# Two attention-recurrence layers, a local-attention and S5 block, feed-forward stages

A Trainium2 kernel in Tile, and a series of changes to it. Each change is traced through the code, then its result is given.

The kernel unrolls two attention layers with their feed-forward stages and a third block of local attention, an S5 scan and a squared-ReLU feed-forward. TensorE multiplies operands split into a high and a low F32R part: `mm3` adds three products per term into PSUM banks, and `WChunk` loads weights into `wraw` tiles whose split parts go to `whi` and `wlo` slots. Activations are kept in `xg` as high and low planes, which `xs` hands to the projections. ScalarE and VectorE evacuate banks, apply gates and norms, and GpSimd takes some elementwise work; Python generators such as `s5` are advanced between projections so that their instructions interleave. Slots per tag and the recorded reads and writes of each tile order the engines.

## The inputs

The reference program's inputs, by name, type and shape:

~~~text
x: float32 [1, 512, 1024]
positions: int32 [1, 512]
w_in: float32 [2, 1024, 6144]
da_lambda: float32 [2, 4, 64]
da_norm: float32 [2, 512]
hg_lb_logits: float32 [2, 2, 512]
hg_norm: float32 [2, 512]
w_a: float32 [2, 512, 1024]
w_b: float32 [2, 512, 1024]
w_o: float32 [2, 1024, 1024]
attn_norm: float32 [2, 1024]
ffn_norm: float32 [2, 1024]
w_gate: float32 [2, 1024, 2816]
w_up: float32 [2, 1024, 2816]
w_down: float32 [2, 2816, 1024]
final_norm: float32 [1024]
norm_mix_pre_2: float32 [1, 1024]
norm_mix_post_2: float32 [1, 1024]
norm_mlp_pre_2: float32 [1, 1024]
norm_mlp_post_2: float32 [1, 1024]
w_in_2: float32 [1, 1024, 3328]
rel_bias_2: float32 [32, 8]
sinks_2: float32 [1, 8]
lam_re_2: float32 [1, 32, 64]
lam_im_2: float32 [1, 32, 64]
log_dt_2: float32 [1, 32]
b_re_2: float32 [1, 32, 64, 16]
b_im_2: float32 [1, 32, 64, 16]
c_re_2: float32 [1, 32, 16, 64]
c_im_2: float32 [1, 32, 16, 64]
d_skip_2: float32 [1, 512]
w_glu_2: float32 [1, 512, 512]
w_attn_branch_2: float32 [1, 512, 1024]
w_ssm_branch_2: float32 [1, 512, 1024]
w_out_2: float32 [1, 1024, 1024]
w_ff_in_2: float32 [1, 1024, 4096]
w_ff_out_2: float32 [1, 4096, 1024]
~~~

## The kernel

This version passes the check below. Parts that the changes do not touch are left out, as marked.

~~~python
from contextlib import ExitStack
from itertools import chain
import math
import numpy as np
import concourse.bass as bass
import concourse.tile as tile
from concourse import mybir
from concourse._compat import with_exitstack
F32 = mybir.dt.float32
F32R = mybir.dt.float32r
I32 = mybir.dt.int32
U8 = mybir.dt.uint8
AF = mybir.ActivationFunctionType
ALU = mybir.AluOpType
AX = mybir.AxisListType
PSUM = bass.MemoryType.PSUM
D = 1024
S = 512
FH = 2816
EPS = 1e-6
LAM_INIT = [0.8 - 0.6 * math.exp(-0.3 * l) for l in range(2)]
LEVELS = [1, 2, 4, 8, 16, 32, 64]
NEG = -1e30
PARAM_ROWS = (("attn_norm", 16), ("ffn_norm", 16), ("final_norm", 8), ("norm_mix_pre_2", 8), ("norm_mix_post_2", 8),
              ("norm_mlp_pre_2", 8), ("da_norm", 8), ("hg_norm", 8), ("hg_lb_logits", 16))
WARM = 4
RIGHT_PAD = 992
MAGIC = 12582912.0
TWO_PI = 2.0 * math.pi
PI_LO = 3.1415925
def _cw():
    a = np.float32(int(TWO_PI * 256) / 256.0)
    r = TWO_PI - float(a)
    b = np.float32(int(r * 2 ** 20) / 2.0 ** 20)
    c = np.float32(r - float(b))
    return float(a), float(b), float(c)
CW = _cw()
# ... lines 38 to 58 left out
def model_kernel(ctx: ExitStack, tc: tile.TileContext, I, O, dbg=None):
    nc = tc.nc
    V, A, P, PE = nc.vector, nc.scalar, nc.gpsimd, nc.tensor
    def pool(stack, name, bufs=1, **kw):
        if "space" not in kw:
            kw["reuse_waits"] = "tile"
        return stack.enter_context(tc.tile_pool(name=name, bufs=bufs, **kw))
    cpool = pool(ctx, "const")
    def pad(p, nbytes):
        p.tile([128, nbytes // 4], F32, name="pad")
# ... lines 69 to 75 left out
    def right_tile(stack, name, shape, dt, tname=None):
        pad(pool(stack, name + "_pad", side="right"), RIGHT_PAD)
        return pool(stack, name, side="right").tile(shape, dt, name=tname or name)
    def mm_ps():
        return mmp.tile([128, 512], F32, name="mm", tag="mm", bufs=3)
    def at_ps():
        return atp.tile([128, 512], F32, name="at", tag="at", bufs=2)
    def hg_ps():
        return atp.tile([128, 512], F32, name="hg", tag="hg", bufs=1)
    def tp_ps():
        return atp.tile([128, 512], F32, name="tp", tag="tp", bufs=1)
    def mi_ps():
        return atp.tile([128, 512], F32, name="mi", tag="mi", bufs=1)
    def stile(shape, tag, dt=F32, bufs=2):
        return sm.tile(shape, dt, name=tag, tag=tag, bufs=bufs)
    def mark(label):
        if dbg is not None and "_marks" in dbg:
            dbg["_marks"].append((label, int(nc.cur_bb.bb.instructions[-1].name.split("-")[1])))
    def dump(name, ap):
        if dbg is not None and name in dbg:
            nc.gpsimd.dma_start(out=dbg[name], in_=ap)
    ident = cpool.tile([128, 128], F32, name="ident")
    prow0 = cpool.tile([8, 128], F32, name="prow0")
    P.dma_start(out=prow0, in_=I["attn_norm"][0].rearrange("(a b) -> a b", b=128))
    A.dma_start(out=ident, in_=I["ident"])
    cf = cpool.tile([128, 128 + 4], F32, name="cf")
# ... lines 102 to 105 left out
    cm = cpool.tile([128, len(LEVELS), 128], U8, name="cm")
    ones = cpool.tile([128, 128], F32R, name="ones")
    V.tensor_scalar(out=ones, in0=ident, scalar1=0.0, scalar2=1.0, op0=ALU.mult, op1=ALU.add)
    inv1024 = cpool.tile([128, 1], F32, name="inv1024")
    V.memset(inv1024, 1.0 / 1024)
    mhalf = cpool.tile([128, 8], F32, name="mhalf")
    V.memset(mhalf, -0.5)
    eps2 = cpool.tile([128, 8], F32, name="eps2")
    V.memset(eps2[:, 0:4], EPS * EPS)
    V.memset(eps2[:, 4:8], EPS)
    fgs = cpool.tile([128, 8], F32, name="fgs")
    pad(cpool, 112)
    ecol = cpool.tile([128, 32], F32, name="ecol")
    V.memset(ecol, math.e)
    prow = cpool.tile([128, 128], F32, name="prow")
    V.memset(prow, 0.0)
    rows = {}
    def load_params(t0):
        nc.sync.dma_start(out=cf, in_=I["cf"])
        r0 = 0
        for name, n in PARAM_ROWS:
            ap = I[name]
            nc.sync.dma_start(out=prow[r0:r0 + n, :], in_=bass.AP(ap.tensor, ap.offset, [[128, n], [1, 128]]))
            rows[name] = r0
            r0 += n
        lamt = t0.tile([128, 8, 64], F32, name="hks", tag="hks", bufs=1)
        da = I["da_lambda"]
        nc.sync.dma_start(out=lamt, in_=bass.AP(da.tensor, da.offset, [[0, 128], [64, 8], [1, 64]]))
        cmt = []
        for a, n, tag in ((0, 4, "hKT"), (4, 3, "hW1")):
            t = t0.tile([128, n, 128], I32, name=tag, tag=tag, bufs=1)
            nc.sync.dma_start(out=t, in_=I["cm"][:, a * 128:(a + n) * 128].rearrange("p (a b) -> p a b", b=128))
            cmt.append((a, n, t))
        return lamt, cmt
    pcol = cpool.tile([128, 128], F32, name="pcol")
    xg = xgp.tile([128, 8, 2, S], F32R, name="xg")
    xd = dp.tile([128, 8, S], F32, name="xd", tag="xd", bufs=1)
    cur = {}
    def x_load(stack):
        cur["xp"] = pool(stack, "xres")
        cur["x"] = cur["xp"].tile([128, 8, S], F32, name="xT")
        for m in range(8):
            nc.sync.dma_start(out=cur["x"][:, m, :], in_=xd[:, m, :])
    def x_store(m, src=None):
        A.dma_start(out=xd[:, m, :], in_=cur["x"][:, m, :] if src is None else src)
    def xs(k):
        return xg[:, k, 0, :], xg[:, k, 1, :]
    def col(name, i):
        return pcol[:, rows[name] + i:rows[name] + i + 1]
    def wsplit(raw, keep=None):
        n = raw.shape[1]
        p, nb = (wp, 6) if keep is None else (keep, 8)
        hi = p.tile([128, 512], F32R, name="whi", tag="whi", bufs=nb)
        lo = p.tile([128, 512], F32R, name="wlo", tag="wlo", bufs=nb)
# ... lines 160 to 162 left out
    class WChunk:
        def __init__(self, W, k0, kn, c0, cn, loader=None, keep=None):
            self.raw = wp.tile([128, 1024], F32, name="wraw", tag="wraw", bufs=4)
# ... lines 166 to 171 left out
        def __call__(self, k, m):
# ... lines 173 to 177 left out
            return tuple(t[:, o:o + m.stop - m.start] for t in self.parts[q])
    def mm3(ps, ah, al, bh, bl, first, last):
        PE.matmul(out=ps, lhsT=ah, rhs=bh, start=first, stop=False)
        PE.matmul(out=ps, lhsT=ah, rhs=bl, start=False, stop=False)
        PE.matmul(out=ps, lhsT=al, rhs=bh, start=False, stop=last)
    def stack_split(src, dst):
        keys = dst.shape[1] == 4
        for c in range(2):
            own, other = slice(c * 64, c * 64 + 64), slice(64 - c * 64, 128 - c * 64)
            A.activation(out=dst[own, c, :], in_=src[own, :], func=AF.Copy)
            if keys:
                A.activation(out=dst[other, c, :], in_=src[own, :], func=AF.Copy)
                P.memset(dst[other, 2 + c, :].bitcast(F32), 0.0)
            V.tensor_tensor(out=dst[own, 2 + c, :] if keys else dst[other, c, :], in0=src[own, :], in1=dst[own, c, :],
                            op=ALU.subtract)
    def mm_stacked(pss, q, k):
        for c in range(2):
            PE.matmul(out=pss[c], lhsT=q[:, c, :], rhs=k[:, c, :], start=True, stop=False)
            PE.matmul(out=pss[c], lhsT=q[:, c, :], rhs=k[:, 2 + c, :], start=False, stop=True)
    def projA(W, c0, nm, xsf, K=8, kbase=0, loader=None, hooks=None):
        pss = [mm_ps() for _ in range(nm)]
        kc = 8 // nm
# ... lines 200 to 210 left out
        return pss
    def projA3(specs, xsf, hooks=None):
        banks = [mm_ps(), mm_ps(), mm_ps(), at_ps(), at_ps(), hg_ps()]
        pss = [banks[0:2], [banks[2], banks[5]], banks[3:5]]
# ... lines 215 to 226 left out
    def rstd_cols(cps):
# ... lines 228 to 232 left out
        return r
    def bcast_cols(r, tag="bc"):
        n = r.shape[1]
        bp = mi_ps()[:, :n * 128]
# ... lines 237 to 242 left out
    def sum_cols(parts, invn):
        cps = mi_ps()
        n = parts[0].shape[1] // 128
        sum_into(cps[:, 0:n], parts, invn)
        return cps[:, 0:n]
    def sum_into(cps, parts, invn):
        for j in range(cps.shape[1]):
            for i, ss in enumerate(parts):
                PE.matmul(out=cps[:, j:j + 1], lhsT=ss[:, j * 128:(j + 1) * 128], rhs=invn, start=i == 0,
                          stop=i == len(parts) - 1)
    class Norm:
        def __init__(self, pre=None, p=None):
            self.pre, self.n = pre, 0
            self.ss = (p or sm).tile([128, 512], F32, name="ss", tag="ss", bufs=1)
        def on(self, m, x):
# ... lines 258 to 260 left out
            else:
                sq = cur["xp"].tile([128, 512], F32, name="sq", tag="sq", bufs=2)
# ... lines 263 to 265 left out
        def finish(self):
            self.cols = rstd_cols(sum_cols([self.ss], inv1024))
            yield
            self.bc = bcast_cols(self.cols)
            yield
    def split_gain(m, x, g):
        A.activation(out=xg[:, m, 0, :], in_=x, func=AF.Copy, scale=g)
        V.scalar_tensor_tensor(out=xg[:, m, 1, :], in0=x, scalar=g, in1=xg[:, m, 0, :], op0=ALU.mult, op1=ALU.subtract)
    class FirstNorm:
        def start(self, ah, va, vb, Win):
            self.xt = [ah.tile([128, 4, 512], F32, name="H4", tag="H4", bufs=2) for _ in range(2)]
            self.xm = [va[:, m, :] for m in range(4)] + [vb[:, m, :] for m in range(4)]
            self.ah, pre = ah, {}
            for q in range(4):
                nc.sync.dma_start(out=self.xt[q // 2][:, :, q % 2 * 256:q % 2 * 256 + 256],
                                  in_=I["x"][0, :, q * 256:q * 256 + 256].rearrange("(t p) c -> p t c", p=128))
                if q % 2 == 0:
                    pre[q] = WChunk(Win, q, 2, 1024, 512)
            wm = ah.tile([128, 512], F32, name="e", tag="e", bufs=3)
            V.memset(wm, 0.0)
            A.activation(out=wm[0:1, 0:1], in_=mhalf[0:1, 0:1], func=AF.Copy)
            gps = mi_ps()
            for _ in range(WARM):
                PE.matmul(out=gps[:, 0:256], lhsT=wm[:, 128:256], rhs=wm[:, 256:512], start=True, stop=True)
            PE.transpose(gps[:, 0:8], prow0, ident[0:8, 0:8])
            self.g0 = stile([128, 8], "g0", bufs=1)
            V.tensor_copy(out=self.g0, in_=gps[:, 0:8])
            for m in range(4):
                self.tile(m)
                if m % 2:
                    pre[0](m // 2, slice(0, 512))
            return pre
        def tile(self, m):
            tp = (at_ps, hg_ps, tp_ps, mi_ps)[m % 4]()
            for t in range(4):
                PE.transpose(tp[:, t * 128:(t + 1) * 128], self.xt[m // 4][:, t, m % 4 * 128:m % 4 * 128 + 128], ident)
            g = self.g0[:, m:m + 1]
            A.activation(out=xg[:, m, 0, :], in_=tp, func=AF.Copy, scale=g)
            V.scalar_tensor_tensor(out=xg[:, m, 1, :], in0=tp, scalar=g, in1=xg[:, m, 0, :],
                                   op0=ALU.mult, op1=ALU.subtract)
            A.copy(out=self.xm[m], in_=tp)
            with tc.high_priority(offset=-300):
                x_store(m, self.xm[m])
        def finish(self):
            for m in range(4, 8):
                self.tile(m)
            yield
            ssc = stile([128, 2, 4], "ssc")
            for hf in range(2):
                if hf:
                    yield
                for t in range(4):
                    junk = self.ah.tile([128, 512], F32, name="rt1", tag="rt1" if t % 2 else "rsh", bufs=1)
                    A.activation(out=junk, in_=self.xt[hf][:, t, :], func=AF.Square, accum_out=ssc[:, hf, t:t + 1])
            self.ms = stile([128, 4], "rc")
            V.tensor_tensor(out=self.ms, in0=ssc[:, 0, :], in1=ssc[:, 1, :], op=ALU.add)
            V.tensor_scalar(out=self.ms, in0=self.ms, scalar1=1.0 / 1024, scalar2=EPS, op0=ALU.mult, op1=ALU.add)
            self.cols = stile([128, 4], "rr")
            P.tensor_tensor(out=self.cols, in0=self.ms, in1=mhalf[:, 0:4], op=ALU.pow)
            yield
            self.bc = bcast_cols(self.cols)
            yield
    nrm1 = FirstNorm()
    roped = dp.tile([128, 2, 512], F32, name="roped", tag="roped", bufs=1)
# ... lines 330 to 340 left out
    nlam = cpool.tile([128, 2], F32, name="nlam")
    lbc = cpool.tile([128, 2, 2, 4], F32, name="lbc")
    dag = cpool.tile([128, 8], F32, name="dag")
    fg = cpool.tile([128, 8], F32, name="fg")
    Rd = dp.tile([8, 384], F32, name="Rd", tag="Rd", bufs=1)
    Rx = dp.tile([8, 128, 384], F32, name="Rx", tag="Rx", bufs=1)
    def rope_tables(t0, ropeC, ropeS):
        def t():
            return t0.tile([128, 512], F32, name="e", tag="e", bufs=3)
        pi = t0.tile([128, 512], I32, name="e", tag="e", bufs=3)
        nc.sync.dma_start(out=pi, in_=I["positions"].to_broadcast([128, 512]))
        pf = t()
        V.tensor_copy(out=pf, in_=pi)
        V.tensor_scalar(out=pf, in0=pf, scalar1=fcol, scalar2=None, op0=ALU.mult)
        tt = t()
        reduce_sin(ropeC, pf, tt, 1)
        reduce_sin(ropeS, pf, tt, 0)
        V.tensor_scalar(out=ropeS, in0=ropeS, scalar1=sgn, scalar2=None, op0=ALU.mult)
        A.dma_start(out=roped[:, 0, :], in_=ropeC)
        A.dma_start(out=roped[:, 1, :], in_=ropeS)
    def small_tables(t0, lamt, cmt):
        PE.transpose(mi0 := tp_ps()[:, 0:128], prow, ident)
        A.copy(out=pcol, in_=mi0)
        lpr = t0.tile([128, 4, 64], F32, name="e", tag="e", bufs=3)
# ... lines 365 to 385 left out
    def lower_bounds(sp):
        b0 = rows["hg_lb_logits"]
        lg = pcol[:, b0:b0 + 16].rearrange("p (d l h) -> p d l h", d=2, l=2)
        mx = sp.tile([128, 2, 4], F32, name="mx")
        V.tensor_tensor(out=mx, in0=lg[:, :, 0, :], in1=lg[:, :, 1, :], op=ALU.max)
        ex = sp.tile([128, 2, 2, 4], F32, name="ex")
# ... lines 392 to 396 left out
        den = sp.tile([128, 2, 4], F32, name="den")
# ... lines 398 to 405 left out
    def bias_table(sp):
# ... lines 407 to 411 left out
        R = sp.tile([8, 384], F32, name="R")
# ... lines 413 to 415 left out
        P.dma_start(out=Rx, in_=Rd.unsqueeze(1).to_broadcast([8, 128, 384]))
    def hl_split(src, dst):
        A.activation(out=dst[:, 0, :], in_=src, func=AF.Copy)
        V.tensor_tensor(out=dst[:, 1, :], in0=src, in1=dst[:, 0, :], op=ALU.subtract)
    def head_norm(out, gain, extra=None):
        ssq = stile([128, 4], "hss")
        for t in range(4):
# ... lines 423 to 440 left out
    def gate(Wg, c0, p, tag, bufs, hooks=None):
        out = []
        for ps in projA(Wg, c0, 2, xs, hooks=hooks):
            g = p.tile([128, 512], F32, name=tag, tag=tag, bufs=bufs)
            V.tensor_tensor(out=g, in0=ps, in1=cur["rbc"], op=ALU.mult)
            A.activation(out=g, in_=g, func=AF.Sigmoid)
            out.append(g)
        return out
    def gated(o, W, gA, loader=None, extra=iter(())):
        for mq in range(4):
            ya = projA(W, mq * 256, 2, lambda k: (o[:, k, 0, :], o[:, k, 1, :]), K=4,
                       loader=loader and (lambda rv, k0, kn: loader(rv, mq)))
            for j in range(2):
                g = gA[mq * 2 + j]
                V.tensor_tensor(out=g, in0=ya[j], in1=g, op=ALU.mult)
            next(extra, None)
    def gated_add(o, W, gA, gB, mrg, extra=iter(())):
        for mq in range(4):
            yb = projA(W, mq * 256, 2, lambda k: (o[:, k, 0, :], o[:, k, 1, :]), K=4)
# ... lines 460 to 465 left out
    def attn_layer(l, nrm, xstack, setup=None):
        Win = I["w_in"][l]
        with ExitStack() as mst:
            with ExitStack() as st:
                op_ = pool(st, "o")
                oA = op_.tile([128, 4, 512], F32, name="oA")
                oB = op_.tile([128, 4, 512], F32, name="oB")
# ... lines 473 to 481 left out
                oAs = mp.tile([128, 4, 2, 512], F32R, name="oAs", tag="oS")
# ... lines 483 to 492 left out
                oBs = mp.tile([128, 4, 2, 512], F32R, name="oBs", tag="oS")
                for h in range(4):
                    hl_split(oB[:, h, :], oBs[:, h])
                def gb(mq):
                    if mq < 2:
                        gB.append(gate(Win, 5120 + (mq + 2) * 256, mp, "gB", 4))
                    return gB[mq]
# ... lines 500 to 515 left out
    def heads(l, Win, nrm, oA, oB, op_, ah):
        Crs = ah.tile([128, 512], F32, name="Crs")
        Srs = ah.tile([128, 512], F32, name="Srs")
        va = ah.tile([128, 4, 512], F32, name="va")
        vb = ah.tile([128, 4, 512], F32, name="vb")
        def projV(c0, dst, hooks=None, pre={}):
            banks = [mm_ps(), mm_ps(), mm_ps(), at_ps()]
            for k0 in range(0, 8, 2):
                w = pre.get(k0) or WChunk(Win, k0, 2, c0, 512)
                for k in range(2):
                    xh, xl = xs(k0 + k)
                    wh, wl = w(k, slice(0, 512))
                    for t in range(4):
                        ts_ = slice(t * 128, (t + 1) * 128)
                        mm3(banks[t], xh[:, ts_], xl[:, ts_], wh, wl, k0 + k == 0, k0 + k == 7)
                if hooks is not None:
                    next(hooks, None)
            rcol = nrm.cols
            for t in range(4):
                A.activation(out=dst[:, t, :], in_=banks[t], func=AF.Copy, scale=rcol[:, t:t + 1])
        def proj_rope(c0, tag):
            mark("proj_" + tag)
            ps = projA(Win, c0, 1, xs)[0]
            t1 = ah.tile([128, 512], F32, name="rt1", tag="rt1", bufs=1)
            sh = ah.tile([128, 512], F32, name="rsh", tag="rsh", bufs=1)
            V.stream_shuffle(out=sh, in_=ps, mask=[(i ^ 8) if i < 16 else i for i in range(32)])
            V.tensor_tensor(out=t1, in0=ps, in1=Crs, op=ALU.mult)
            V.tensor_tensor(out=sh, in0=sh, in1=Srs, op=ALU.mult)
            V.tensor_tensor(out=t1, in0=t1, in1=sh, op=ALU.add)
            dst = ah.tile([128, 2 if tag == "aq" else 4, 512], F32R, name=tag, tag=tag, bufs=2)
            stack_split(t1, dst)
            return dst
        def left_keys(H4, hh):
            KT = ah.tile([128, 512], F32, name="hKT", tag="hKT", bufs=1)
            A.copy(out=KT.rearrange("p (n two h) -> p n two h", two=2, h=hh), in_=halves(H4, 0, 3, hh, 0, 512))
            return KT
        def proj_h(h, rest=None):
            mark(f"projH{h}")
            ps = projA(Win, 1536 + h * 128, 1, xs)[0]
            q = ah.tile([128, 512], F32, name="hq", tag="hq", bufs=1)
            V.tensor_tensor(out=q, in0=ps, in1=rbc, op=ALU.mult)
            H4 = ah.tile([128, 4, 512], F32, name="H4", tag="H4", bufs=2)
            F2 = ah.tile([128, 2, 512], F32, name="F2", tag="F2", bufs=1)
            for d in range(2):
                ps = projA(Win, 2048 + d * 512 + h * 128, 1, xs)[0]
                z = ah.tile([128, 512], F32, name="hz", tag="hz", bufs=1)
# ... lines 562 to 565 left out
                if l == 1:
# ... lines 567 to 569 left out
                    V.tensor_scalar(out=kk, in0=kk, scalar1=om, scalar2=None, op0=ALU.mult)
                V.tensor_tensor(out=H4[:, 2 if d == 0 else 1, :], in0=q, in1=F2[:, d, :], op=ALU.mult)
            KT = left_keys(H4, 1)
            ks = ah.tile([128, 512], F32, name="hks", tag="hks", bufs=1)
            V.tensor_tensor(out=ks, in0=H4[:, 0, :], in1=H4[:, 3, :], op=ALU.add)
            if rest is not None:
                rest()
                mark(f"projH{h}")
            dps = hg_ps()
            for b in range(4):
                sl = slice(b * 128, (b + 1) * 128)
                PE.matmul(out=dps[:, sl], lhsT=ks[:, sl], rhs=q[:, sl], start=True, stop=True)
            Wd = ah.tile([128, 4, 128], F32, name="hWd", tag="hWd", bufs=2)
            A.copy(out=Wd.rearrange("p a b -> p (a b)"), in_=dps)
            ps = projA(Win, 3584 + h * 128, 1, xs)[0]
            sg = op_.tile([128, 512], F32, name="hsg", tag="hsg", bufs=3)
# ... lines 586 to 588 left out
        def attn(h, q, k):
            o = mi_ps()
            for i in range(4):
# ... lines 592 to 598 left out
                for c in range(2):
# ... lines 600 to 602 left out
                    e = ah.tile([128, 512], F32, name="e", tag="e", bufs=3)
# ... lines 604 to 614 left out
                wT = ah.tile([128, 512], F32, name="wT", tag="wT", bufs=2)
# ... lines 616 to 622 left out
            yield
        def halves(H4, a, b, hh, off, n):
            x = H4[:, a, off:off + n]
            return bass.AP(x.tensor, x.offset, [list(x.ap[0]), [2 * hh, n // (2 * hh)], [(b - a) * 512 + hh, 2], [1, hh]])
        def hgrn(h, H4, F2, Wd, sg, KT):
            T = F2
            W1 = ah.tile([128, 4, 128], F32, name="hW1", tag="hW1", bufs=1)
            kF, qB, qF, kB = (H4[:, i, :] for i in range(4))
            for li, hh in enumerate(LEVELS + [128]):
                nb = 512 // (2 * hh)
                mark(f"hgrn{h}")
                if hh <= 64:
                    ps = hg_ps()
                    n2 = 64 // hh
                    if li:
                        KT = left_keys(H4, hh)
# ... lines 639 to 652 left out
                for half in range(2):
                    v = H4[:, 2 * half:2 * half + 2, :].rearrange("p d (n two h) -> p d n two h", two=2, h=hh)
                    tgt = v[:, :, :, half, :]
                    mul = Tv[:, :, :, 1 - half]
                    if hh == 128 and half == 0:
                        for d in range(2):
                            for n in range(nb):
                                A.activation(out=tgt[:, d, n, :], in_=tgt[:, d, n, :], func=AF.Copy,
                                             scale=mul[:, d, n:n + 1])
                    elif hh == 1:
                        V.tensor_tensor(out=tgt.rearrange("p d n h -> p d (n h)"),
                                        in0=tgt.rearrange("p d n h -> p d (n h)"), in1=mul, op=ALU.mult)
                    else:
                        V.tensor_tensor(out=tgt, in0=tgt, in1=mul.unsqueeze(3).to_broadcast([128, 2, nb, hh]),
                                        op=ALU.mult)
                if hh < 128:
                    T2 = ah.tile([128, 2, nb], F32, name="hT", tag=f"hT{hh}", bufs=1)
                    V.tensor_tensor(out=T2, in0=Tv[:, :, :, 0], in1=Tv[:, :, :, 1], op=ALU.mult)
                    T = T2
# ... lines 672 to 678 left out
            KT = ah.tile([128, 512], F32, name="hKT", tag="hKT", bufs=1)
# ... lines 680 to 686 left out
            St = ah.tile([128, 256], F32, name="hSt", tag="hSt", bufs=1)
# ... lines 688 to 699 left out
        def proj_a(h):
            k = proj_rope(512 + h * 128, "ak")
            return proj_rope(h * 128, "aq"), k
        def both(*gens):
            gens = list(gens)
            while gens:
                for g in list(gens):
                    n = 2 if getattr(g, "__name__", "") == "hgrn" else 1
                    for _ in range(n):
                        if next(g, "end") == "end":
                            gens.remove(g)
                            break
        mark("projV")
        hooks = nrm.finish()
        projV(1024, va, hooks, nrm.start(ah, va, vb, Win) if l == 0 else {})
        if l == 0:
            raw = load_params(ah)
            rope_tables(ah, Crs, Srs)
            small_tables(ah, *raw)
        mark("projV")
        projV(3072, vb, hooks)
# ... lines 721 to 736 left out
    def ffn_layer(l, nrm, on_x, extra=None):
        xT = cur["x"]
        with ExitStack() as st:
# ... lines 740 to 743 left out
            def up(j, pg=None, pu=None):
                mark("up")
                pg = pg or projA(I["w_gate"][l], j * 128, 2, xs)
                ss = []
                for ps in pg:
                    s = fp.tile([128, 512], F32, name="s", tag="s", bufs=4)
                    V.tensor_tensor(out=s, in0=ps, in1=rbc, op=ALU.mult)
                    A.activation(out=s, in_=s, func=AF.Silu)
                    ss.append(s)
                pu = pu or projA(I["w_up"][l], j * 128, 2, xs)
                for i in range(2):
                    V.tensor_tensor(out=ss[i], in0=pu[i], in1=ss[i], op=ALU.mult)
                    a = fp.tile([128, 2, 512], F32R, name="a", tag="a", bufs=12)
                    hl_split(ss[i], a)
                    acts[j + i] = a
            def down(g, last):
                mark("down")
                g0, n = groups[g]
                for mq in range(4):
                    pss = projA(I["w_down"][l], mq * 256, 2, lambda k: (acts[g0 + k][:, 0, :], acts[g0 + k][:, 1, :]),
                                K=n, kbase=g0)
                    for i in range(2):
                        m = mq * 2 + i
                        t = fp.tile([128, 512], F32, name="dt", tag="dt", bufs=2)
# ... lines 768 to 791 left out
    C = 4
    NC_ = S // C
    BTd = dp.tile([128, 16, 2, 128], F32, name="BTd", tag="BTd", bufs=1)
    CAd = dp.tile([128, 16, 2, 128], F32, name="CAd", tag="CAd", bufs=1)
    Td = dp.tile([128, 16, 128], F32, name="Td", tag="Td", bufs=1)
    Rtd = dp.tile([128, 2, 16, NC_], F32, name="Rtd", tag="Rtd", bufs=1)
    def mul(o, a, b, eng=V):
        eng.tensor_tensor(out=o, in0=a, in1=b, op=ALU.mult)
    def sub(o, a, b, eng=V):
        eng.tensor_tensor(out=o, in0=a, in1=b, op=ALU.subtract)
    def add(o, a, b, eng=V):
        eng.tensor_tensor(out=o, in0=a, in1=b, op=ALU.add)
    def cmul(dr, di, ar, ai, br, bi, tmp, eng=V):
        mul(dr, ar, br, eng)
        mul(tmp, ai, bi, eng)
# ... lines 807 to 810 left out
    mg4 = cpool.tile([128, 16], F32, name="mg4")
    s5c = cpool.tile([128, 6, 16], F32, name="s5c")
    def s5_setup(sp):
        fr, fi, abr, abi, e4c, e4s = (s5c[:, j, :] for j in range(6))
        raw = sp.tile([16, 3, 128], F32, name="praw")
# ... lines 816 to 818 left out
        ld = sp.tile([16, 2], F32, name="pld")
# ... lines 820 to 829 left out
        pp = sp.tile([128, 12, 16], F32, name="pp")
# ... lines 831 to 865 left out
    def s5_params(sp, tiles):
        dsk = sp.tile([32, 16], F32, name="dsk")
        ap = I["d_skip_2"]
        A.dma_start(out=dsk, in_=bass.AP(ap.tensor, ap.offset, [[1, 32], [32, 16]]))
        zero = sp.tile([128, 4, 128], F32, name="zero")
# ... lines 871 to 874 left out
        def bcs(a, i, n):
            return a[:, 4 * i:4 * i + 4].unsqueeze(2).to_broadcast([128, 4, n])
        for i in tiles:
            bb = sp.tile([128, 2, 4, 16], F32, name="bb", tag="bb", bufs=1)
# ... lines 879 to 881 left out
            BA = sp.tile([128, 4, 2, C, 16], F32, name="BA", tag="BA", bufs=1)
            tm = sp.tile([128, 4, 32], F32, name="tm", tag="tm", bufs=1)
            tm2 = sp.tile([128, 4, 32], F32, name="tm2", tag="tm2", bufs=1)
# ... lines 885 to 889 left out
            Z = sp.tile([128, 4, 2, C, 2, 16], F32, name="Z", tag="Z", bufs=1)
# ... lines 891 to 895 left out
            R = sp.tile([128, 2, 4, NC_], F32, name="Rt", tag="Rt", bufs=1)
            ec = sp.tile([128, 5, 4], F32, name="ec", tag="ec", bufs=1)
# ... lines 898 to 902 left out
            rt = sp.tile([128, 4, NC_ // 2], F32, name="rtt", tag="rtt", bufs=1)
# ... lines 904 to 914 left out
            cd = sp.tile([128, 2, 2, 64], F32, name="cd", tag="cd", bufs=1)
# ... lines 916 to 920 left out
            BT = sp.tile([128, 4, 2, 128], F32, name="BT", tag="BT", bufs=1)
# ... lines 922 to 931 left out
            CA = sp.tile([128, 4, 2, C + 1, 32], F32, name="CA", tag="CA", bufs=1)
# ... lines 933 to 951 left out
            T0 = sp.tile([32, 4, 128], F32, name="T0", tag="T0", bufs=1)
# ... lines 953 to 1002 left out
    ud = dp.tile([512, C, NC_], F32, name="ud", tag="ud", bufs=1)
    zd = dp.tile([512, C, NC_], F32, name="zd", tag="zd", bufs=1)
    def local_attention(lp, oL, kvp):
        bt = lp.tile([128, 2, 4, 256], F32, name="bt")
# ... lines 1007 to 1010 left out
        sk = lp.tile([128, 2, 4], F32, name="sk")
        si = I["sinks_2"]
        A.dma_start(out=sk, in_=bass.AP(si.tensor, si.offset, [[0, 128], [4, 2], [1, 4]]))
        def qload(rv, k0, kn, i):
            for kv in range(2):
                nc.sync.dma_start(out=rv[:, :, kv * 64:kv * 64 + 64],
                                  in_=Win[k0 * 128:(k0 + kn) * 128, kv * 256 + i * 64:kv * 256 + i * 64 + 64]
                                  .rearrange("(k p) c -> p k c", p=128))
        mark("kv")
        pad(lp, 992)
        kt = lp.tile([128, 512], F32, name="kt", tag="kt", bufs=1)
        V.tensor_tensor(out=kt, in0=kvp[0], in1=rbc, op=ALU.mult)
        kh = lp.tile([128, 4, 512], F32R, name="kh")
        stack_split(kt, kh)
        vt = lp.tile([128, 512], F32, name="vt", tag="kt", bufs=1)
# ... lines 1026 to 1029 left out
        vk = lp.tile([128, 4, 128], F32, name="vk")
# ... lines 1031 to 1033 left out
        for i in range(4):
            ps = projA(Win, 0, 1, xs, loader=lambda rv, k0, kn: qload(rv, k0, kn, i))[0]
            qt = lp.tile([128, 512], F32, name="qt", tag="qt", bufs=1)
            V.tensor_tensor(out=qt, in0=ps, in1=rbc, op=ALU.mult)
            qh = lp.tile([128, 2, 512], F32R, name="qh", tag="qh", bufs=4)
# ... lines 1039 to 1041 left out
        for n in range(4):
            j0 = 128 if n == 0 else 0
            pT = lp.tile([128, 2, 2, 4, 128], F32, name="pT", tag="pT", bufs=1)
            kb0 = j0 // 128
            for i0 in (0, 2):
# ... lines 1047 to 1051 left out
                for kv in range(2):
                    lg = lp.tile([128, 2, 256], F32, name="lg", tag="lg", bufs=3)
# ... lines 1054 to 1084 left out
    def s5(sp, U4, z):
        for i in range(4):
            BT = sp.tile([128, 4, 2, 128], F32, name="BT", tag="BT", bufs=1)
            A.dma_start(out=BT, in_=BTd[:, 4 * i:4 * i + 4])
            CA = sp.tile([128, 4, 2, 128], F32, name="CA", tag="CA", bufs=2)
            A.dma_start(out=CA, in_=CAd[:, 4 * i:4 * i + 4])
            T = sp.tile([128, 4, 128], F32, name="T", tag="T", bufs=2)
            A.dma_start(out=T, in_=Td[:, 4 * i:4 * i + 4])
            R = sp.tile([128, 2, 4, NC_], F32, name="R", tag="R", bufs=2)
            A.dma_start(out=R, in_=Rtd[:, :, 4 * i:4 * i + 4, :])
            ma = sp.tile([128, 4, NC_], F32, name="ma", tag="ma", bufs=1)
# ... lines 1096 to 1103 left out
            def big(tag, bufs=1):
                return sp.tile([128, 512], F32, name=tag, tag=tag, bufs=bufs)
# ... lines 1106 to 1115 left out
            hr, hi = big("hr"), big("hi")
            tq3, tq4 = big("tq"), big("tq2")
            mul(hr, xr, Rc)
            mul(tq3, xi, Rs)
            sub(hr, hr, tq3)
            mul(hi, xi, Rc)
            mul(tq4, xr, Rs)
            add(hi, hi, tq4)
            yield
            py = hg_ps()
            for s in range(4):
                PE.matmul(out=py[:, s * NC_:(s + 1) * NC_], lhsT=T[:, s, :], rhs=U4[:, 4 * i + s, :], start=True, stop=False)
# ... lines 1128 to 1138 left out
    with ExitStack() as mst:
        with ExitStack() as st:
            op_ = pool(st, "o2")
            oL = op_.tile([128, 4, 512], F32, name="oL")
            z = op_.tile([128, 4, 512], F32, name="z")
            gp_ = pool(st, "gates2")
            def aload(rv, mq):
                W = I["w_attn_branch_2"][0]
                for kv in range(2):
                    nc.sync.dma_start(out=rv[kv * 64:kv * 64 + 64, :, :],
                                      in_=W[kv * 256:kv * 256 + 256, mq * 256:(mq + 1) * 256]
                                      .rearrange("(i d) c -> d i c", d=64))
            with ExitStack() as s0:
                up_ = pool(s0, "u2")
                U4 = up_.tile([128, 16, NC_], F32, name="U4")
                with ExitStack() as s2:
                    lp = pool(s2, "la")
                    mark("u")
                    for i in range(2):
                        for j, ps in enumerate(first[1 + i]):
                            u = lp.tile([128, C, NC_], F32, name="u", tag="u", bufs=2)
# ... lines 1160 to 1166 left out
                oLs = ol_.tile([128, 4, 2, 512], F32R, name="oLs")
                for i in range(4):
                    hl_split(oL[:, i, :], oLs[:, i])
                with ExitStack() as s2:
                    scan = s5(pool(s2, "s5"), U4, z)
                    def steps(n):
                        mark("s5")
                        for _ in range(n):
                            next(scan, None)
                    gA, gB = [], []
                    for mq in range(4):
                        mark("gateA2")
                        gA += gate(Win, 1280 + mq * 256, gp_, "gA", 8)
                        if mq == 3:
                            steps(1)
                    for mq in range(3):
                        mark("gateB2")
                        gB.append(gate(Win, 2304 + mq * 256, gp_, "gB", 8))
                        steps(1)
                    mark("w_attn")
                    gated(oLs, I["w_attn_branch_2"][0], gA, aload, extra=map(steps, (0, 1, 0, 0)))
# ... lines 1188 to 1190 left out
            zs = mp.tile([128, 4, 2, 512], F32R, name="zs", tag="zz")
            for i in range(4):
                hl_split(z[:, i, :], zs[:, i])
            sg = mp.tile([128, 8, 512], F32, name="sg")
            zg = mp.tile([128, 4, 2, 512], F32R, name="zg", tag="zz")
# ... lines 1196 to 1211 left out
        with ExitStack() as st:
            yo = pool(st, "yo").tile([128, 8, 512], F32, name="yo")
# ... lines 1214 to 1222 left out
            def hsl(hs):
                return slice(hs * 256, hs * 256 + 256)
            def last_pair(w, hs, p, k0, ps):
                for m in range(2):
                    for k in range(k0, k0 + 4):
                        wh, wl = w[p, k0](k - k0, slice(m * 128, (m + 1) * 128))
                        mm3(ps[p][:, m * 256:(m + 1) * 256], wh, wl, mrg[:, k, 0, hsl(hs)], mrg[:, k, 1, hsl(hs)],
                            m == 0 and k == 0, m == 1 and k == 7)
            def evac(hs, p, ps):
                sq = cur["xp"].tile([128, 512], F32, name="sq", tag="sq", bufs=2)
                A.activation(out=sq, in_=ps[p], func=AF.Square)
                for j in range(2):
                    A.activation(out=yo[:, 4 + 2 * p + j, hsl(hs)], in_=ps[p][:, hsl(j)], func=AF.Copy,
                                 scale=gpost[4 + 2 * p + j])
                ss = pn.ss[:, hsl(hs)]
                if p == 1:
                    return [ss, sq[:, hsl(0)], sq[:, hsl(1)]]
                for j in range(2):
                    V.tensor_tensor(out=ss, in0=ss, in1=sq[:, hsl(j)], op=ALU.add)
            def residual(hs, bc, m0, m1):
                for m in range(m0, m1):
                    ym, xm = yo[:, m, hsl(hs)], xT[:, m, hsl(hs)]
                    V.tensor_tensor(out=ym, in0=ym, in1=bc, op=ALU.mult)
                    V.tensor_tensor(out=xm, in0=xm, in1=ym, op=ALU.add)
                    g = col("norm_mlp_pre_2", m)
                    A.activation(out=xg[:, m, 0, hsl(hs)], in_=xm, func=AF.Copy, scale=g)
                    V.scalar_tensor_tensor(out=xg[:, m, 1, hsl(hs)], in0=xm, scalar=g, in1=xg[:, m, 0, hsl(hs)],
                                           op0=ALU.mult, op1=ALU.subtract)
            w = {(p, k0): WChunk(I["w_out_2"][0], k0, 4, 512 + p * 256, 256, keep=keep) for p in range(2) for k0 in (0, 4)}
# ... lines 1252 to 1289 left out
    with ExitStack() as st:
        xk = right_tile(st, "xk", [128, 4, D], F32)
        hp = pool(st, "hid", side="right")
        def token_major(ms):
            for m in ms:
                tp = (tp_ps, mi_ps)[m % 2]()
                for t in range(4):
                    PE.transpose(tp[:, t * 128:(t + 1) * 128], xT[:, m, t * 128:(t + 1) * 128], ident)
                A.copy(out=xk[:, :, m * 128:(m + 1) * 128], in_=tp.rearrange("p (a b) -> p a b", b=128))
# ... lines 1299 to 1309 left out
        gpb = fp.tile([128, D], F32, name="gpb")
        gp = I["norm_mlp_post_2"]
        A.dma_start(out=gpb, in_=bass.AP(gp.tensor, gp.offset, [[0, 128], [1, D]]))
        acc = fp.tile([128, 4, D], F32, name="acc")
        ssq = fp.tile([128, 4, 4], F32, name="ssq")
        r2 = fp.tile([128, 4], F32, name="r2")
        acts = {}
        def up(g):
            for j in range(g * 8, g * 8 + 8, 2):
                for i, ps in enumerate(first[j // 2] if j < 6 else projA(I["w_ff_in_2"][0], j * 128, 2, xs)):
                    t = hp.tile([128, 512], F32, name="t", tag="t", bufs=3)
                    A.activation(out=t, in_=ps, func=AF.Relu)
                    V.tensor_tensor(out=t, in0=t, in1=t, op=ALU.mult)
                    a = hp.tile([128, 2, 512], F32R, name="a", tag="a", bufs=16)
                    hl_split(t, a)
                    acts[j + i] = a
        W2 = I["w_ff_out_2"][0]
        sp3 = fp.tile([128, 4], F32, name="sp3")
        def squares(t, cq):
            jk = fp.tile([128, 256], F32, name="jk", tag="jk", bufs=2)
            A.activation(out=jk, in_=acc[:, t, cq * 256:cq * 256 + 256], func=AF.Square, accum_out=ssq[:, t, cq:cq + 1])
        def evac(g, t, csl, o):
            dst = acc[:, t, csl]
            if g == 0:
                A.activation(out=dst, in_=o, func=AF.Copy, scale=r2[:, t:t + 1])
            else:
                V.scalar_tensor_tensor(out=dst, in0=o, scalar=r2[:, t:t + 1], in1=dst, op0=ALU.mult, op1=ALU.add)
        def down_half(g, ch):
            pss = [at_ps(), at_ps(), tp_ps(), mi_ps()] if ch == 0 else [mm_ps(), mm_ps(), mm_ps(), hg_ps()]
            csl = slice(ch * 512, ch * 512 + 512)
            for k0 in range(0, 8, 2):
                w = WChunk(W2, g * 8 + k0, 2, ch * 512, 512)
                for k in range(2):
                    for t in range(4):
                        a = acts[g * 8 + k0 + k]
                        tsl = slice(t * 128, (t + 1) * 128)
                        wh, wl = w(k, slice(0, 512))
                        mm3(pss[t], a[:, 0, tsl], a[:, 1, tsl], wh, wl, k0 + k == 0, k0 + k == 7)
            for t in range(4):
                evac(g, t, csl, pss[t])
                if g == 3:
                    for cq in (2 * ch, 2 * ch + 1):
                        squares(t, cq)
                    P.tensor_tensor(out=acc[:, t, csl], in0=acc[:, t, csl], in1=gpb[:, csl], op=ALU.mult)
        def down(g):
            down_half(g, 0)
            if g < 3:
                down_half(g, 1)
        def finish():
            for k0 in (0, 2, 4, 6):
                raw = WChunk(W2, 24 + k0, 2, 512, 512).raw
                for k in range(2):
                    hl_split(raw[:, k * 512:(k + 1) * 512], xg[:, k0 + k])
            def scaled(t):
                s1 = stile([128, 1], "fs")
                V.scalar_tensor_tensor(out=s1, in0=ssq[:, t, 3:4], scalar=1.0 / 1024, in1=sp3[:, t:t + 1],
                                       op0=ALU.mult, op1=ALU.add)
                rs = stile([128, 1], "frs")
                P.tensor_tensor(out=rs, in0=s1, in1=mhalf[:, 0:1], op=ALU.pow)
                return rs
            def store(t, rs):
                for hf in range(2):
                    cs = slice(hf * 512, hf * 512 + 512)
                    if t < 3 and hf == 1:
                        A.activation(out=acc[:, t, cs], in_=acc[:, t, cs], func=AF.Copy, scale=rs)
                        P.tensor_tensor(out=acc[:, t, cs], in0=acc[:, t, cs], in1=xk[:, t, cs], op=ALU.add)
                    else:
                        V.scalar_tensor_tensor(out=acc[:, t, cs], in0=acc[:, t, cs], scalar=rs, in1=xk[:, t, cs],
                                               op0=ALU.mult, op1=ALU.add)
                    (A if t == 3 and hf == 1 else nc.sync).dma_start(out=O["out"][0, t * 128:(t + 1) * 128, cs], in_=acc[:, t, cs])
            def columns(t, c0, cn):
                o = mm_ps()[:, 0:cn]
                tsl = slice(t * 128, (t + 1) * 128)
                cs = slice(c0 - 512, c0 - 512 + cn)
                for k in range(8):
                    a = acts[24 + k]
                    mm3(o, a[:, 0, tsl], a[:, 1, tsl], xg[:, k, 0, cs], xg[:, k, 1, cs], k == 0, k == 7)
                dst = acc[:, t, c0:c0 + cn]
                V.scalar_tensor_tensor(out=dst, in0=o, scalar=r2[:, t:t + 1], in1=dst, op0=ALU.mult, op1=ALU.add)
                for cq in range(c0 // 256, (c0 + cn) // 256):
                    squares(t, cq)
                return dst
            def gain(dst, c0, cn):
                V.tensor_tensor(out=dst, in0=dst, in1=gpb[:, c0:c0 + cn], op=ALU.mult)
            def partial(t, n):
                V.tensor_reduce(out=sp3[:, t:t + 1], in_=ssq[:, t, 0:n], axis=AX.X, op=ALU.add)
                V.tensor_scalar(out=sp3[:, t:t + 1], in0=sp3[:, t:t + 1], scalar1=1.0 / 1024, scalar2=EPS,
                                op0=ALU.mult, op1=ALU.add)
            rs = None
            for t in range(4):
                if t < 3:
                    dst, c0, cn = columns(t, 512, 512), 512, 512
                else:
                    dst = columns(t, 512, 256)
                    if rs is not None:
                        store(t - 1, rs)
                        rs = None
                    partial(t, 3)
                    gain(dst, 512, 256)
                    dst, c0, cn = columns(t, 768, 256), 768, 256
                if t < 3:
                    partial(t, 3)
                if rs is not None:
                    store(t - 1, rs)
                rs = scaled(t)
                gain(dst, c0, cn)
            store(3, rs)
        up(0)
        for t in range(4):
            A.activation(out=acc[:, t, :], in_=xk[:, t, :], func=AF.Square, accum_out=ssq[:, t, 0:1])
        V.tensor_scalar(out=r2, in0=ssq[:, :, 0], scalar1=1.0 / 1024, scalar2=EPS, op0=ALU.mult, op1=ALU.add)
        V.reciprocal(out=r2, in_=r2)
# ... lines 1422 to 1429 left out
def kernel(**inputs):
# ... lines 1431 to 1434 left out
    for name, a in list(inputs.items()) + list(shape_constants().items()):
        a = np.ascontiguousarray(a)
        arrays[f"in_{name}_dram"] = a
        I[name] = nc.dram_tensor(f"in_{name}_dram", a.shape, mybir.dt.from_np(a.dtype), kind="ExternalInput").ap()
    O = {"out": nc.dram_tensor("out_0_dram", (1, S, D), F32, kind="ExternalOutput").ap()}
# ... lines 1440 to 1444 left out
~~~

## The check

Each version is built for the chip and then run in the instruction-level simulator with its race detector on. The run must end, and the outputs must be finite and agree with the reference within bounds. A version can fail by a data race (a PSUM bank conflict among them), a semaphore race, a deadlock, NaN or inf, wrong values, a read of memory that it has not written, or a refusal by the build. The simulator fills memory that was never written with NaN and refuses most reads of bytes that still belong to an earlier tile. Tile gives a tile its slot at its first write; tiles of one tag take their slots in the order in which the code first writes them, while other ready work may be reordered; a deadlock over slots is found when the kernel is built.

## Change 1, to the kernel above

~~~diff
--- before.py
+++ after.py
@@ -1182,9 +1182,8 @@
                     for mq in range(3):
                         mark("gateB2")
                         gB.append(gate(Win, 2304 + mq * 256, gp_, "gB", 8))
-                        steps(1)
-                    mark("w_attn")
-                    gated(oLs, I["w_attn_branch_2"][0], gA, aload, extra=map(steps, (0, 1, 0, 0)))
+                        if mq < 2:
+                            steps(1)
             dump("oL", oL)
             mp = pool(st, "mg2")
             mark("glu")
~~~

The change drops the `gated` call that multiplies the `w_attn_branch_2` projection of `oLs` into `gA`, and runs `steps(1)` after only the first two `gateB2` gates. Two things are to be checked: whether `scan` is still advanced far enough for `s5` to write all of `z` before `hl_split` reads it, and whether `gA` still holds gate times attention branch when it is merged.

`s5` is a generator. Its `for i in range(4):` body holds an unconditional `yield` ahead of `py = hg_ps()`, and `steps(n)` calls `next(scan, None)` n times. `if mq == 3:` gives one call and `if mq < 2:` gives two, so `scan` receives 3 calls. Each call stops at the next `yield`, so the third gets no further than the `yield` of i = 2. The code behind it is not emitted for i = 2, and i = 3 never begins.

Each iteration handles one quarter, as `U4[:, 4 * i + s, :]` shows, so two quarters of the scan's output have no producer. `hl_split(z[:, i, :], zs[:, i])` still reads all four planes of `z`. It meets bytes that `z` never received, and the simulator refuses that read.

`gate` leaves a bare sigmoid in each tile of `gA`. The line `V.tensor_tensor(out=g, in0=ya[j], in1=g, op=ALU.mult)` in `gated` is no longer reached for them, and `oLs` loses its reader. That second fault makes values wrong, but outputs are compared only after the run ends, and the read of `z` stops it first.

Verdict: it reads memory that it has not written, or goes out of bounds.

Result: the version read memory that it had not written, or went out of bounds.

~~~text
RuntimeError: Attempt to read data for sbuf tensor z_14325 (id: 2221) accessed memory that's potentially conflicting with
  - xT_10720 (line 146, id: 1693)
~~~

## Change 2, to the kernel above

~~~diff
--- before.py
+++ after.py
@@ -1325,6 +1325,13 @@
                     acts[j + i] = a
         W2 = I["w_ff_out_2"][0]
         sp3 = fp.tile([128, 4], F32, name="sp3")
+        def group(o, w, g, k0, t, ks, cs):
+            first = last = True
+            tsl = slice(t * 128, (t + 1) * 128)
+            for k in ks:
+                a = acts[g * 8 + k0 + k]
+                wh, wl = w(k, cs)
+                mm3(o, a[:, 0, tsl], a[:, 1, tsl], wh, wl, first and k0 + k == 0, last and k0 + k == 7)
         def squares(t, cq):
             jk = fp.tile([128, 256], F32, name="jk", tag="jk", bufs=2)
             A.activation(out=jk, in_=acc[:, t, cq * 256:cq * 256 + 256], func=AF.Square, accum_out=ssq[:, t, cq:cq + 1])
@@ -1356,10 +1363,7 @@
             if g < 3:
                 down_half(g, 1)
         def finish():
-            for k0 in (0, 2, 4, 6):
-                raw = WChunk(W2, 24 + k0, 2, 512, 512).raw
-                for k in range(2):
-                    hl_split(raw[:, k * 512:(k + 1) * 512], xg[:, k0 + k])
+            w = {k0: WChunk(W2, 24 + k0, 2, 512, 512) for k0 in (0, 2, 4, 6)}
             def scaled(t):
                 s1 = stile([128, 1], "fs")
                 V.scalar_tensor_tensor(out=s1, in0=ssq[:, t, 3:4], scalar=1.0 / 1024, in1=sp3[:, t:t + 1],
@@ -1379,11 +1383,8 @@
                     (A if t == 3 and hf == 1 else nc.sync).dma_start(out=O["out"][0, t * 128:(t + 1) * 128, cs], in_=acc[:, t, cs])
             def columns(t, c0, cn):
                 o = mm_ps()[:, 0:cn]
-                tsl = slice(t * 128, (t + 1) * 128)
-                cs = slice(c0 - 512, c0 - 512 + cn)
-                for k in range(8):
-                    a = acts[24 + k]
-                    mm3(o, a[:, 0, tsl], a[:, 1, tsl], xg[:, k, 0, cs], xg[:, k, 1, cs], k == 0, k == 7)
+                for k0 in (0, 2, 4, 6):
+                    group(o, w[k0], 3, k0, t, range(2), slice(c0 - 512, c0 - 512 + cn))
                 dst = acc[:, t, c0:c0 + cn]
                 V.scalar_tensor_tensor(out=dst, in0=o, scalar=r2[:, t:t + 1], in1=dst, op0=ALU.mult, op1=ALU.add)
                 for cq in range(c0 // 256, (c0 + cn) // 256):
@@ -1404,11 +1405,9 @@
                     if rs is not None:
                         store(t - 1, rs)
                         rs = None
-                    partial(t, 3)
                     gain(dst, 512, 256)
                     dst, c0, cn = columns(t, 768, 256), 768, 256
-                if t < 3:
-                    partial(t, 3)
+                partial(t, 3)
                 if rs is not None:
                     store(t - 1, rs)
                 rs = scaled(t)
~~~

The change has `finish` multiply from four `WChunk` objects through a new `group` function instead of from weights split into `xg`, and makes one `partial(t, 3)` call serve every `t`. Two things are to be checked: whether the `whi` and `wlo` slots can hold every split part that later `t` reuse, and whether `partial` sums three finished `ssq` columns before `scaled` reads `sp3`.

`WChunk.__call__` returns slices of `self.parts[q]`, tiles that the object stores. A chunk of 2 × 512 columns makes two parts, each one `whi` and one `wlo`, and without `keep` each tag has 6 slots. The four chunks need 8. `columns(0, 512, 512)` fills six slots with k = 0 to 5 and needs a seventh for k = 6.

The first `whi` is released after its last reader, `columns(3, 768, 256)`. The two calls for t = 3 take the fourth and fifth `mm` tiles, and `mm` has `bufs=3`. Its slots hold the sums of t = 0, 1 and 2, all lacking k = 6 and 7. So the seventh `whi` waits for the matmuls of t = 3, these wait for an `mm` slot, the slot waits for the evacuation of t = 0, and that waits for k = 6, which needs the seventh `whi`. The circle is closed and the build stops.

`partial(t, 3)` is in order: `down_half(3, 0)` writes `ssq` columns 0 and 1, `columns` writes column 2 for every `t`, and `scaled` follows.

Verdict: it deadlocks.

Result: the version deadlocked.

~~~text
DeadlockException: Deadlock detected!
Tile whi_19422 (needed by I-19424, InstActivation from kernel.py::160) is waiting for a slot of tag 'whi' (without tag= or offset=, a tile's tag is its name) of pool 'wts' (bufs=6); all of that tag's slots are held by whi_19380, whi_19387, whi_19394, whi_19401, whi_19408, whi_19415.
Tile mm_19532 (needed by I-19533, InstMatmult from kernel.py::180) is waiting for a slot of tag 'mm' (without tag= or offset=, a tile's tag is its name) of pool 'mmps' (bufs=3); all of that tag's slots are held by mm_19379, mm_19448, mm_19490.
If the tiles on a line above must be live at the same time, raise bufs= for their tag or give some of them another tag.
  line 1439, in kernel: with tile.TileContext(nc) as tc:
~~~

## Change 3, to the kernel above

~~~diff
--- before.py
+++ after.py
@@ -1356,10 +1356,7 @@
             if g < 3:
                 down_half(g, 1)
         def finish():
-            for k0 in (0, 2, 4, 6):
-                raw = WChunk(W2, 24 + k0, 2, 512, 512).raw
-                for k in range(2):
-                    hl_split(raw[:, k * 512:(k + 1) * 512], xg[:, k0 + k])
+            w = {k0: WChunk(W2, 24 + k0, 2, 512, 512) for k0 in (0, 2, 4, 6)}
             def scaled(t):
                 s1 = stile([128, 1], "fs")
                 V.scalar_tensor_tensor(out=s1, in0=ssq[:, t, 3:4], scalar=1.0 / 1024, in1=sp3[:, t:t + 1],
@@ -1404,11 +1401,9 @@
                     if rs is not None:
                         store(t - 1, rs)
                         rs = None
-                    partial(t, 3)
                     gain(dst, 512, 256)
                     dst, c0, cn = columns(t, 768, 256), 768, 256
-                if t < 3:
-                    partial(t, 3)
+                partial(t, 3)
                 if rs is not None:
                     store(t - 1, rs)
                 rs = scaled(t)
~~~

The change replaces the loop in `finish` that splits `W2` chunks into `xg` with a dictionary `w` of `WChunk` objects, and calls `partial(t, 3)` at one point for every `t`. Two things are to be checked: whether `partial` for the last `t` sums three finished `ssq` columns before `scaled` reads `sp3`, and whether `xg` holds the split `W2` weights when `columns` multiplies by it.

`squares` writes `ssq` columns 0 and 1 in `down_half(3, 0)`. For t < 3, `columns(t, 512, 512)` writes columns 2 and 3. For t = 3, `columns(t, 512, 256)` writes column 2 and `columns(t, 768, 256)` writes column 3. The single `partial(t, 3)` stands behind all of these and ahead of `rs = scaled(t)`, and `gain` writes only `acc`. Three finished columns are summed for every `t`, so this place holds.

`columns` still multiplies by `xg[:, k, 0, cs]` and `xg[:, k, 1, cs]`. The removed loop was what put the W2 rows of chunks 24 to 31 there. The new `w` is local to `finish`, and no later line of `finish` reads it. `xg` therefore keeps what `residual` wrote: `xm` times the `norm_mlp_pre_2` gain, with features on partitions and tokens along the columns.

These bytes are written and finite, so no read is refused. For all 512 tokens the last group's share of columns 512 to 1023 becomes a product of `acts` with activations in place of weights. `ssq` columns 2 and 3 inherit the error, so the row scale is wrong as well, and the outputs disagree with the reference.

Verdict: it gives wrong values.

Result: the version gave wrong values.

~~~text
output 0 (1, 512, 1024): relative error 7.966e-01 (under 2e-2 is asked for); farthest at (0, 62, 515): 6.429574489593506 for -1.6586010456085205
~~~

## Change 4, to the kernel above

~~~diff
--- before.py
+++ after.py
@@ -276,11 +276,15 @@
             self.xt = [ah.tile([128, 4, 512], F32, name="H4", tag="H4", bufs=2) for _ in range(2)]
             self.xm = [va[:, m, :] for m in range(4)] + [vb[:, m, :] for m in range(4)]
             self.ah, pre = ah, {}
-            for q in range(4):
-                nc.sync.dma_start(out=self.xt[q // 2][:, :, q % 2 * 256:q % 2 * 256 + 256],
-                                  in_=I["x"][0, :, q * 256:q * 256 + 256].rearrange("(t p) c -> p t c", p=128))
-                if q % 2 == 0:
-                    pre[q] = WChunk(Win, q, 2, 1024, 512)
+            def rows_apart(rv):
+                for k in range(2):
+                    A.dma_start(out=rv[:, k, :], in_=Win[k * 128:(k + 1) * 128, 1024:1536])
+            pre[0] = WChunk(Win, 0, 2, 1024, 512, rows_apart)
+            for m, n in ((0, 1), (1, 1), (2, 2), (4, 2), (6, 2)):
+                nc.sync.dma_start(out=self.xt[m // 4][:, :, m % 4 * 128:(m % 4 + n) * 128],
+                                  in_=I["x"][0, :, m * 128:(m + n) * 128].rearrange("(t p) c -> p t c", p=128))
+                if m == 2:
+                    pre[2] = WChunk(Win, 2, 2, 1024, 512)
             wm = ah.tile([128, 512], F32, name="e", tag="e", bufs=3)
             V.memset(wm, 0.0)
             A.activation(out=wm[0:1, 0:1], in_=mhalf[0:1, 0:1], func=AF.Copy)
@@ -290,13 +294,16 @@
             PE.transpose(gps[:, 0:8], prow0, ident[0:8, 0:8])
             self.g0 = stile([128, 8], "g0", bufs=1)
             V.tensor_copy(out=self.g0, in_=gps[:, 0:8])
-            for m in range(4):
+            for m in range(2):
                 self.tile(m)
-                if m % 2:
-                    pre[0](m // 2, slice(0, 512))
+                pre[0](m, slice(0, 512))
             return pre
+        def later(self, k):
+            if k < 3:
+                for m in (2 * k + 2, 2 * k + 3):
+                    self.tile(m)
         def tile(self, m):
-            tp = (at_ps, hg_ps, tp_ps, mi_ps)[m % 4]()
+            tp = (hg_ps, tp_ps)[m % 2]()
             for t in range(4):
                 PE.transpose(tp[:, t * 128:(t + 1) * 128], self.xt[m // 4][:, t, m % 4 * 128:m % 4 * 128 + 128], ident)
             g = self.g0[:, m:m + 1]
~~~

The change loads `x` in finer pieces and the first weight chunk through `rows_apart`, transposes two tiles in `start`, adds a method `later`, and alternates `tile` between two PSUM tags. Two things are to be checked: whether every `xg` slice is written by a `tile(m)` call before `projV` reads it, and whether the new loads fill every part of `self.xt` that `tile` transposes.

`tile(m)` writes `xg[:, m, 0, :]` and `xg[:, m, 1, :]`. `start` now calls it for m = 0 and 1, and `finish` calls it with `for m in range(4, 8):`. Only the new method `later` would reach m = 2 and 3. `projV` runs k0 = 0, 2, 4, 6 and after each pass calls `next(hooks, None)`, which advances `finish`; nothing in `projV` or `finish` calls `later`. The pass k0 = 0 reads planes 0 and 1, the first `next` emits tiles 4 to 7, and the pass k0 = 2 takes `xs(2)` as its stationary operand. Plane 2 has no writer, so the matmul reads bytes of `xg` that were never written, and the check fails there.

The loads themselves are complete. The pairs (0, 1), (1, 1) and (2, 2) fill columns 0:128, 128:256 and 256:512 of `self.xt[0]`; (4, 2) and (6, 2) fill both halves of `self.xt[1]`. `rows_apart` fills `rv[:, k, :]` for both k of its chunk.

The missing calls also skip `x_store` for m = 2 and 3, leaving two planes of `xd` unwritten for `x_load`. The matmul belongs to the first projection in `heads` and is met first.

Verdict: it reads memory that it has not written, or goes out of bounds.

Result: the version read memory that it had not written, or went out of bounds.

~~~text
RuntimeError: Attempt to read data for sbuf tensor xg_98 (id: 18) accessed memory that's uninitialized
~~~
